# A change to a kernel

A Trainium2 kernel in raw Bass for eight cores. Each change is traced through the code before it is run; then its result is given, and at the end why.

## The inputs

From the reference program:

~~~python
D_MODEL = 2048
BATCH = 4
SEQ = 2048
DEPTH = 1
DEC_BATCH = 128
DEC_SEQ = 4
D_A = D_MODEL // 2
D_B = D_MODEL - D_A
DK = 128
H_A = D_A // DK
DV = D_A // H_A
CONV_W = 3
N_META = 16
CHUNK = 64
D_FF = -(-8 * D_MODEL // (3 * 256)) * 256
ALPHA = (2 * DEPTH) ** 0.25
BETA = (8 * DEPTH) ** -0.25
LN_EPS = 1e-5
RMS_EPS = 1e-6
N_IN = 2 * H_A * DK + 2 * H_A * DV + 3 * D_B
def setup_inputs(seed: int = 0) -> dict:
    key = jax.random.key(seed)
    ks = jax.random.split(key, 24)
    nrm = lambda i, shape: jax.random.normal(ks[i], shape, jnp.float32)
    col_scale = jnp.concatenate([
        jnp.ones((2 * H_A * DK,)),
        jnp.full((H_A * DV,), BETA),
        jnp.ones((H_A * DV + 2 * D_B,)),
        jnp.full((D_B,), BETA),
    ]).astype(jnp.float32)
    return {
        "x_prompt": nrm(0, (BATCH, SEQ, D_MODEL)),
        "x_sample": nrm(1, (DEC_BATCH, DEC_SEQ, D_MODEL)),
        "state_hgrn": 0.5 * nrm(2, (DEPTH, DEC_BATCH, H_A, DK, DV)),
        "state_conv": nrm(3, (DEPTH, DEC_BATCH, CONV_W - 1, D_B)),
        "meta_tokens": nrm(4, (N_META, D_MODEL)),
        "ln0_g": 1.0 + 0.02 * nrm(5, (D_MODEL,)),
        "ln0_b": 0.02 * nrm(6, (D_MODEL,)),
        "w_in": nrm(7, (DEPTH, D_MODEL, N_IN)) * D_MODEL ** -0.5 * col_scale,
        "b_f": 0.1 * nrm(8, (DEPTH, H_A * DK)),
        "lb_param": 0.1 * nrm(9, (DEPTH + 1, H_A * DK)),
        "gnorm_g": 1.0 + 0.02 * nrm(10, (DEPTH, H_A * DV)),
        "conv_w": nrm(11, (DEPTH, CONV_W, D_B)) * CONV_W ** -0.5,
        "w_o": nrm(12, (DEPTH, D_MODEL, D_MODEL)) * D_MODEL ** -0.5 * BETA,
        "ln1_g": 1.0 + 0.02 * nrm(13, (DEPTH, D_MODEL)),
        "ln1_b": 0.02 * nrm(14, (DEPTH, D_MODEL)),
        "w_gate": nrm(15, (DEPTH, D_MODEL, D_FF)) * D_MODEL ** -0.5,
        "w_up": nrm(16, (DEPTH, D_MODEL, D_FF)) * D_MODEL ** -0.5,
        "w_down": nrm(17, (DEPTH, D_FF, D_MODEL)) * D_FF ** -0.5 * BETA,
        "ln2_g": 1.0 + 0.02 * nrm(18, (DEPTH, D_MODEL)),
        "ln2_b": 0.02 * nrm(19, (DEPTH, D_MODEL)),
    }
~~~

## The kernel

This version passes the check below. Parts that the changes do not touch are left out, as marked.

~~~python
import os
import numpy as np
from contextlib import ExitStack
import concourse.bass as bass
import concourse.mybir as mybir
from concourse.bass_utils import run_bass_kernel_spmd
F32 = mybir.dt.float32
BF16 = mybir.dt.bfloat16
AF = mybir.ActivationFunctionType
ALU = mybir.AluOpType
D = 2048
KC = 16
NH = 8
# ... lines 14 to 18 left out
TO = 1090
OC = 2
SC = 1026
TP = 1040
NSLOT = 3
# ... lines 24 to 30 stand in the diff
C_ID = 0
C_MASK = 128
C_SMASK = 256
C_SEL = 320
C_FLAG = 336
C_ONES = 337
NCONST = 337 + 128
NLN = 18
NFG = 11
# ... lines 40 to 52 left out
class Sig:
    def __init__(self, sem, keys, step=1):
        self.sem = sem
        self.at = {k: step * (i + 1) for i, k in enumerate(keys)}
    def part(self, first, n):
# ... lines 58 to 63 stand in the diff
        units.append(("col", 256, "w_in", 1024 + 256 * u))
    for u in range(4):
        units.append(("col", 256, "w_in", 2048 + 256 * u))
    for H in range(2):
        for i in range(4):
            h = 4 * H + i
            units.append(("col", 128, "w_in", 1024 + 128 * h))
            units.append(("col", 128, "w_in", 128 * h))
        for u in range(2):
            units.append(("col", 256, "w_in", 2048 + 512 * H + 256 * u))
        for u in range(2):
            units.append(("col", 256, "w_in", 3072 + 512 * H + 256 * u))
        for j in range(4 * H, 4 * H + 4):
            units.append(("col", 128, "w_in", 5120 + 128 * j))
            units.append(("col", 128, "w_in", 6144 + 128 * j))
# ... lines 79 to 90 stand in the diff
U_H = [8, 32]
U_WO = 56
U_F = 64
U_GROWN = 66
GROWN_ORDER = [3, 4, 0, 1, 2]
def unit_slot(u):
    return u % NSLOT if u < U_GROWN else GROWN_ORDER[(u - U_GROWN) % 5]
def unit_uses():
    fills, last, out = {}, {}, []
# ... lines 100 to 103 left out
        last[s] = u
    return out
UNIT_USES = unit_uses()
def build_nc():
    nc = bass.Bass("TRN2", target_bir_lowering=False)
    def din(name, shape):
        return nc.dram_tensor(name, shape, F32, kind="ExternalInput").ap()
    def dout(name, shape):
        return nc.dram_tensor(name, shape, F32, kind="ExternalOutput").ap()
    xo = din("xo", [1024, D]); xs = din("xs", [66, D]); xp = din("xp", [TP, D])
    sh = din("sh", [16, NH, 128, 128]); scin_d = din("sc", [32, 1024])
# ... lines 115 to 125 left out
    with es:
        def sb(name, shape, dt=F32):
            return es.enter_context(nc.sbuf_tensor(name, shape, dt))
        arA = sb("arA", [128, KC * TO], BF16)
# ... lines 130 to 133 left out
        misc = sb("misc", [128, 5120], F32)
# ... lines 135 to 146 left out
        C2s = sb("C2s", [128, NH, 16], F32)
        mvs = sb("mvs", [128, 9, 2], F32)
        stt_ = [sb("stt%d" % i, [128, 4, 6], F32) for i in range(4)]
        mv_ = [sb("mv%d" % i, [128, 2], F32) for i in range(4)]
        sm_ = [sb("sm%d" % i, [128, 4], F32) for i in range(4)]
        ulast = sb("ulast", [128, 8, 2], F32)
        ps = es.enter_context(nc.psum_tensor("ps", [128, 8, 512], F32))
# ... lines 154 to 157 left out
        hT = xnT
# ... lines 159 to 169 left out
        g2 = arC[:, DOFF:DOFF + 4 * TO].rearrange("p (h t) -> p h t", h=4)
        EOFF = DOFF + 4360
        tt = [arC[:, EOFF + i * TO:EOFF + (i + 1) * TO] for i in range(4)]
        katok = tt[0][:, 0:512].bitcast(BF16).rearrange("p (h k) -> p h k", h=NH)
        tmpS = tt[3][:, 0:1024].rearrange("p (h v) -> p h v", h=NH)
        resid = [arC[:, 2048 * j:2048 * (j + 1)] for j in range(8)] + [rsamp[:]]
        Sin = [misc[:, 512 * i:512 * (i + 1)].rearrange("p (h v) -> p h v", h=4) for i in range(4)]
# ... lines 177 to 185 stand in the diff
        gsq = misc[:, 3584:4096]
        gon = misc[:, 4096:4608]
        scT = misc[:, 4608:4864].rearrange("p (j s) -> p j s", j=8)
        ulast_s = misc[:, 4864:5120].rearrange("p (j s) -> p j s", j=8)
        grs = rsamp[:, 0:512]
# ... lines 191 to 197 left out
        cout2 = misc[:2, 2560:3584]
# ... lines 199 to 201 left out
        sel = cst[:, C_SEL:C_SEL + 16]
        flag = cst[:, C_FLAG:C_FLAG + 1]
        ones = cst[:, C_ONES:C_ONES + 128]
        bfneg = cols[:, 0:8]; oml = cols[:, 8:16]; omlf = cols[:, 16:24]; gn = cols[:, 24:32]
        cw = cols[:, 32:56].rearrange("p (j i) -> p j i", i=3)
        noml = cols[:, 56:64]
        g0c = cols[:, 64:80]; b0c = cols[:, 80:96]; g1c = cols[:, 96:112]; b1c = cols[:, 112:128]
# ... lines 209 to 215 stand in the diff
            if kind == "col":
                return flat[:, 0:KC * width].rearrange("p (k c) -> p k c", k=KC)
            return flat.rearrange("p (k c) -> p k c", k=2)
        def sem(name):
            return es.enter_context(nc.semaphore(name))
        def sig(name, keys, step=1):
            return Sig(sem(name), list(keys), step)
        heads = range(NH)
        hh2 = [(h, f) for h in range(NH) for f in range(2)]
        gla9 = [(H, c) for H in range(2) for c in range(9)]
        gla8 = [(H, c) for H in range(2) for c in range(8)]
        samp = [(H, j) for H in range(2) for j in range(16)]
        bar = sem("bar")
        ld_cst = sem("ld_cst"); ld_vec = sem("ld_vec"); ld_sc = sem("ld_sc")
        vec_t = sem("vec_t"); vec_c = sem("vec_c"); lb_d = sem("lb_d"); lb_a = sem("lb_a"); omlf_d = sem("omlf_d")
# ... lines 231 to 237 stand in the diff
        pz_b = sig("pz_b", heads); pz_d = sig("pz_d", heads); pz_e = sig("pz_e", heads)
        pz_ka = sig("pz_ka", heads); pz_c = sig("pz_c", heads)
        pv_fm = sig("pv_fm", range(18)); pv_ev = sig("pv_ev", range(18))
        ps_t = sig("ps_t", range(9)); ps_ka = sig("ps_ka", range(9)); ps_kv = sig("ps_kv", range(9))
        ps_tm = sig("ps_tm", range(9)); ps_S = sig("ps_S", range(9))
        z_fm = sig("z_fm", heads); q_fm = sig("q_fm", heads)
        z_sg = sig("z_sg", hh2); z_ln = sig("z_ln", hh2); z_b = sig("z_b", hh2); z_d = sig("z_d", hh2)
        z_e = sig("z_e", hh2); z_ka = sig("z_ka", hh2); q_si = sig("q_si", hh2); q_e = sig("q_e", hh2)
        q_a = sig("q_a", hh2); q_eb = sig("q_eb", hh2); q_b = sig("q_b", hh2)
        v_fm = sig("v_fm", gla9); v_ev = sig("v_ev", gla9)
        g_fm = sig("g_fm", heads); g_si = sig("g_si", heads); g_mg = sig("g_mg", heads)
# ... lines 249 to 255 left out
        a_tm = sig("a_tm", gla8); a_S = sig("a_S", gla8); a_r = sig("a_r", gla9); a_lg = sig("a_lg", gla9)
        a_rs = sig("a_rs", gla9); a_on = sig("a_on", gla9); a_out = sig("a_out", gla9)
        a_si = sig("a_si", range(2)); a_ks = sig("a_ks", range(2))
        st_sp = sem("st_sp")
        ld_si = [sem("ld_si%d" % i) for i in range(4)]
        si_b = sig("si_b", samp); si_o = sig("si_o", samp)
        f_t1 = sem("f_t1"); f_c1 = sem("f_c1"); f_t2 = sem("f_t2"); f_c2 = sem("f_c2"); st_c = sem("st_c")
        ld_A = sem("ld_A"); ld_B = sem("ld_B"); ln_sc = sig("ln_sc", range(2))
        ld_r = [sem("ld_r%d" % i) for i in range(9)]
        r_n = sig("r_n", range(9)); r_g = sig("r_g", range(9)); r_b = sig("r_b", range(9))
# ... lines 266 to 279 stand in the diff
            unit_done[u] = (pz_fm, 2 * u + 1)
            unit_done[U_V + u] = (pv_fm, 9 * (u // 2) + 8)
        for H in range(2):
            for i in range(4):
                unit_done[U_H[H] + 2 * i] = (z_fm, 4 * H + i)
                unit_done[U_H[H] + 2 * i + 1] = (q_fm, 4 * H + i)
                unit_done[U_H[H] + 12 + 3 * i] = (c_fm, 4 * H + i)
                unit_done[U_H[H] + 13 + 3 * i] = (x_fm, 4 * H + i)
                unit_done[U_H[H] + 14 + 3 * i] = (b_fm, 4 * H + i)
            for i in range(2):
                unit_done[U_H[H] + 8 + i] = (v_fm, (H, 8))
# ... lines 291 to 301 stand in the diff
        def w_wait(e, u):
            e.wait_ge(w_ld[unit_slot(u)], 16 * (UNIT_USES[u][0] + 1))
        xsrc = [xp[c0:c0 + R, :] for c0, R in PRE_TILES] + [xo[128 * j:128 * (j + 1), :] for j in range(8)] + [xs[:, :]]
        rsrc = [xo[128 * j:128 * (j + 1), :] for j in range(8)] + [xs[0:64, :]]
        ydst = [y_own[128 * j:128 * (j + 1), :] for j in range(8)] + [y_samp[:, :]]
        def tensor_program(e):
            def fm(wv, cb, xT, groups, banks):
                ins = None
                for k in range(KC):
                    for gi, (c0, c1) in enumerate(groups):
# ... lines 312 to 327 left out
            def ln0_T(t):
                e.wait_ge(ln_xn.sem, ln_xn.at[t])
# ... lines 330 to 347 left out
            for h in range(NH):
                u = h // 2
                w_wait(e, u)
                if h > 0:
                    e.wait_ge(pz_sg.sem, pz_sg.at[h - 1])
                fm(unit_view(u), 128 * (h % 2), xnT_pre, PRE_GROUPS, [0, 1, 2]).then_inc(pz_fm.sem)
# ... lines 354 to 358 left out
            for half in range(2):
                for ti, (c0, R) in enumerate(PRE_TILES):
                    n = 9 * half + ti
                    if ti == 0:
                        w_wait(e, U_V + 2 * half)
                        w_wait(e, U_V + 2 * half + 1)
                    if n >= 3:
                        e.wait_ge(pv_ev.sem, pv_ev.at[n - 3])
                    v_tile([unit_view(U_V + 2 * half), unit_view(U_V + 2 * half + 1)], xnT_pre, c0, R, n % 3).then_inc(pv_fm.sem)
# ... lines 368 to 385 left out
            barrier(e, 1)
# ... lines 387 to 464 left out
            for H in range(2):
                b = U_H[H]
                for i in range(4):
                    h = 4 * H + i
                    w_wait(e, b + 2 * i)
# ... lines 470 to 474 left out
                    fm(unit_view(b + 2 * i), 0, xnT, OWN_GROUPS, [0, 1, 2]).then_inc(z_fm.sem)
                    w_wait(e, b + 2 * i + 1)
                    if i > 0:
                        e.wait_ge(q_si.sem, q_si.at[(h - 1, 1)])
                    fm(unit_view(b + 2 * i + 1), 0, xnT, OWN_GROUPS, [3, 4, 5]).then_inc(q_fm.sem)
                w_wait(e, b + 8)
                w_wait(e, b + 9)
                for ti, (c0, R) in enumerate(OWN_TILES):
                    if ti >= 2:
                        e.wait_ge(v_ev.sem, v_ev.at[(H, ti - 2)])
                    v_tile([unit_view(b + 8), unit_view(b + 9)], xnT, c0, R, 6 + ti % 2).then_inc(v_fm.sem)
                for i in range(4):
                    h = 4 * H + i
                    if i % 2 == 0:
                        w_wait(e, b + 10 + i // 2)
# ... lines 490 to 495 left out
                    fm(unit_view(b + 10 + i // 2), 128 * (i % 2), xnT, OWN_GROUPS, [0, 1, 2] if i % 2 == 0 else [3, 4, 5]).then_inc(g_fm.sem)
# ... lines 497 to 499 left out
                for jj in range(4):
                    j = 4 * H + jj
                    w_wait(e, b + 12 + 3 * jj)
                    if jj > 0:
                        e.wait_ge(b_y.sem, b_y.at[j - 1])
                    fm(unit_view(b + 12 + 3 * jj), 0, xnT, OWN_GROUPS, [0, 1, 2]).then_inc(c_fm.sem)
                    gla_piece(H, 3 * jj + 1)
                    w_wait(e, b + 13 + 3 * jj)
                    e.wait_ge(c_ev.sem, c_ev.at[j])
                    fm(unit_view(b + 13 + 3 * jj), 0, xnT, OWN_GROUPS, [0, 1, 2]).then_inc(x_fm.sem)
                    gla_piece(H, 3 * jj + 2)
                    w_wait(e, b + 14 + 3 * jj)
                    e.wait_ge(x_u.sem, x_u.at[j])
                    fm(unit_view(b + 14 + 3 * jj), 0, xnT, OWN_GROUPS, [0, 1, 2]).then_inc(b_fm.sem)
# ... lines 514 to 523 left out
            barrier(e, 2)
            for n in range(8):
                w_wait(e, U_WO + n)
# ... lines 527 to 536 left out
            for t, (c0, R) in enumerate(OWN_TILES):
                e.wait_ge(n_xn.sem, n_xn.at[t])
                if t >= 2:
                    e.wait_ge(n_ea.sem, n_ea.at[t - 2])
                    e.wait_ge(n_ed.sem, n_ed.at[t - 2])
                ln_transposes(resid[t], R, 4 * (t % 2)).then_inc(n_T.sem)
            barrier(e, 3)
            def samp_kv(j):
                e.wait_ge(u_km.sem, u_km.at[j])
                if j > 0:
                    e.wait_ge(u_S.sem, u_S.at[j - 1])
                for h in range(NH):
# ... lines 549 to 589 stand in the diff
            def rstd(sm, mv, R, mv_sig, lg_sig, rs_sig, t):
                e.wait_ge(mv_sig.sem, mv_sig.at[t])
                act(sm[:R, 2:3], mv[:R, 1:2], AF.Ln, bias=LN_EPS).then_inc(lg_sig.sem)
                e.wait_ge(lg_sig.sem, lg_sig.at[t])
                act(sm[:R, 0:1], sm[:R, 2:3], AF.Exp, scale=-0.5).then_inc(rs_sig.sem)
            def ln0_norm(t):
                q, R = t % 4, LN_ROWS[t]
                xt = xst[ln_slot(t)]
                rstd(sm_[q], mv_[q], R, ln_mv, ln_lg, ln_rs, t)
                e.wait_ge(ln_nb.sem, ln_nb.at[t])
                act(xt[:R], xt[:R], AF.Identity, scale=sm_[q][:R, 0:1], bias=sm_[q][:R, 1:2]).then_inc(ln_xn.sem)
            def ln_evac(dstT, pieces, b0, gc, bc):
                ins = None
                for kb in range(KC):
                    if (kb // 4) % 2 == 0:
                        for (r0, nr, c0) in pieces:
                            o = (kb % 4) * 128 + r0
                            ins = act(dstT[:, kb, c0:c0 + nr], ps[:, b0 + kb // 4, o:o + nr], AF.Identity,
                                      scale=gc[:, kb:kb + 1], bias=bc[:, kb:kb + 1])
# ... lines 609 to 624 left out
            act(scT.rearrange("p j s -> p (j s)"), ps[:, 0, 0:256], AF.Copy).then_inc(sct_a)
# ... lines 626 to 631 left out
            for h in range(NH):
# ... lines 633 to 643 left out
                act(tt[1][:, 16:TP], tt[0][:, 16:TP], AF.Ln, scale=nomlf[:, h:h + 1], bias=1.0).then_inc(pz_ln.sem)
                e.wait_ge(pz_d.sem, pz_d.at[h])
                act(tt[3][:, 0:TP], tt[1][:, 0:TP], AF.Exp, scale=-1.0).then_inc(pz_e.sem)
# ... lines 647 to 655 left out
            for half in range(2):
                for ti, (c0, R) in enumerate(PRE_TILES):
                    n = 9 * half + ti
                    e.wait_ge(pv_fm.sem, pv_fm.at[n])
                    act(v_pre[:R, ti, 512 * half:512 * half + 512], ps[:R, n % 3, 0:512], AF.Copy).then_inc(pv_ev.sem)
                    if half == 1:
# ... lines 662 to 666 left out
                        act(katok[:R].rearrange("p h k -> p (h k)"), psb[:R, 3, 0:1024], AF.Copy).then_inc(ps_ka.sem)
            barrier(e, 1)
            def split_evac(dst, banks, h, func, done, **kw):
                act(dst[:, 0:512], ps[:, banks[0], 0:512], func, **kw)
                act(dst[:, 512:514], ps[:, banks[1], 0:2], func, **kw).then_inc(done.sem)
                act(dst[:, 514:1024], ps[:, banks[1], 2:512], func, **kw)
                act(dst[:, 1024:1090], ps[:, banks[2], 0:66], func, **kw).then_inc(done.sem)
            def head(H, i):
# ... lines 675 to 679 left out
                for hf, (a0, a1) in enumerate(HALVES):
                    e.wait_ge(z_sg.sem, z_sg.at[(h, hf)])
                    act(tt[1][:, a0:a1], tt[0][:, a0:a1], AF.Ln, scale=noml[:, h:h + 1], bias=1.0).then_inc(z_ln.sem)
# ... lines 683 to 690 left out
                    act(tt[3][:, a0:a1], tt[1][:, a0:a1], AF.Exp, scale=-1.0).then_inc(z_e.sem)
# ... lines 692 to 694 left out
                for hf, (a0, a1) in enumerate(HALVES):
                    act(tt[3][:, a0:a1], tt[1][:, a0:a1], AF.Exp).then_inc(q_e.sem)
                    e.wait_ge(q_a.sem, q_a.at[(h, hf)])
                    act(tt[3][:, a0:a1], tt[2][:, a0:a1], AF.Exp).then_inc(q_eb.sem)
            def state_copy(H, c):
# ... lines 700 to 703 left out
                act(Sb[:, hs, :], Sf[:, hs, :], AF.Copy).then_inc(s_cp.sem)
            def piece_A(H, c):
# ... lines 706 to 709 left out
                act(gkatok[q][:R, :, :].rearrange("p h k -> p (h k)"), psb[:R, 3, 0:512], AF.Copy).then_inc(a_gk.sem)
# ... lines 711 to 716 left out
            def piece_C(H, c):
# ... lines 718 to 721 left out
                act(grs[:, 0:ncol], ps[:, 4, 0:ncol], AF.Ln, scale=1.0 / 128.0, bias=RMS_EPS).then_inc(a_lg.sem)
                e.wait_ge(a_lg.sem, a_lg.at[(H, c)])
                act(grs[:, 0:ncol], grs[:, 0:ncol], AF.Exp, scale=-0.5).then_inc(a_rs.sem)
            def samp_copy(H, j):
                sl, n = j % 4, 16 * H + j
                e.wait_ge(ld_si[sl], 16 * (n // 4 + 1))
                if n >= 4:
                    e.wait_ge(si_o.sem, n - 3)
                act(Sjb[sl], Sin[sl], AF.Copy).then_inc(si_b.sem)
# ... lines 731 to 756 left out
            for H in range(2):
                for i in range(4):
                    head(H, i)
                for ti, (c0, R) in enumerate(OWN_TILES):
                    e.wait_ge(v_fm.sem, v_fm.at[(H, ti)])
                    act(v_tok[:R, ti, 0:512], ps[:R, 6 + ti % 2, 0:512], AF.Copy).then_inc(v_ev.sem)
# ... lines 763 to 770 left out
                for jj in range(4):
# ... lines 772 to 782 left out
                    act(ulast_s[:, j, :].rearrange("p (s t) -> p s t", t=2),
                        tt[2][:, 0:96].rearrange("p (s t) -> p s t", t=6)[:, :, 4:6], AF.Copy).then_inc(x_ul.sem)
                    gla_piece(H, 3 * jj + 3)
            e.wait_ge(f_t1, 1)
            act(cout2, ps[:2, 0:2, :].rearrange("p b c -> p (b c)"), AF.Copy).then_inc(f_c1)
            e.wait_ge(f_t2, 1)
            act(cout, ps[:32, 2:4, :].rearrange("p b c -> p (b c)"), AF.Copy).then_inc(f_c2)
            barrier(e, 2)
            for t, (c0, R) in enumerate(OWN_TILES):
                e.wait_ge(ld_r[t], 16)
                act(resid[t][:R], resid[t][:R], AF.Identity, scale=mvs[:R, t, 0:1], bias=mvs[:R, t, 1:2]).then_inc(r_n.sem)
            for t in range(10):
                if t < 9:
# ... lines 796 to 798 left out
                    act(resid[t][:R], resid[t][:R], AF.Identity, scale=sm_[q][:R, 0:1], bias=sm_[q][:R, 1:2]).then_inc(n_xn.sem)
                if t > 0:
                    c0, R = OWN_TILES[t - 1]
                    e.wait_ge(n_T.sem, n_T.at[t - 1])
                    ln_evac(hT, [(0, R, c0)], 4 * ((t - 1) % 2), g1c, b1c).then_inc(n_ea.sem)
            barrier(e, 3)
            def silu_gate(m):
                n = H_GROUPS[m % 3][1] - H_GROUPS[m % 3][0]
                e.wait_ge(f_gu.sem, f_gu.at[m])
                if m >= 2:
                    e.wait_ge(f_ac.sem, f_ac.at[m - 2])
                act(sgt[m % 2][:, 0:n], ps[:, 0 if m % 2 == 0 else 2, 0:n], AF.Silu).then_inc(f_sg.sem)
            for m in range(12 * NFG):
                silu_gate(m)
# ... lines 813 to 820 stand in the diff
            def scalar(out, in0, s1, op0, s2=None, op1=None):
                if op1 is None:
                    return e.tensor_scalar(out=out, in0=in0, scalar1=s1, scalar2=None, op0=op0)
                return e.tensor_scalar(out=out, in0=in0, scalar1=s1, scalar2=s2, op0=op0, op1=op1)
            def fused(out, in0, s, in1, op0, op1):
                return e.scalar_tensor_tensor(out=out, in0=in0, scalar=s, in1=in1, op0=op0, op1=op1)
            def stats(src, R, q, t, bn_sig, mv_sig):
                for i in range(4):
                    ins = e.bn_stats(out=stt_[q][:R, i, :], in_=src[:R, i * 512:(i + 1) * 512])
                ins.then_inc(bn_sig.sem)
                e.wait_ge(bn_sig.sem, bn_sig.at[t])
                e.bn_aggr(out=mv_[q][:R, :], in_=stt_[q][:R].rearrange("p a b -> p (a b)")).then_inc(mv_sig.sem)
            def neg_mean(R, q, t, mv_sig, rs_sig, nb_sig):
                e.wait_ge(mv_sig.sem, mv_sig.at[t])
                e.wait_ge(rs_sig.sem, rs_sig.at[t])
                fused(sm_[q][:R, 1:2], mv_[q][:R, 0:1], -1.0, sm_[q][:R, 0:1], ALU.mult, ALU.mult).then_inc(nb_sig.sem)
            def ln0_stats(t):
# ... lines 838 to 841 left out
                if t >= 9:
                    e.wait_ge(ln_nb.sem, ln_nb.at[t])
# ... lines 844 to 883 left out
            for h in range(NH):
# ... lines 885 to 890 left out
                e.tensor_tensor_scan(out=tt[2][:, 0:TP], data0=mask_pre[:, :], data1=tt[1][:, 0:TP],
                                     initial=0.0, op0=ALU.mult, op1=ALU.add).then_inc(pz_b.sem)
# ... lines 893 to 896 left out
                tensor(d3, b3, b3[:, :, 64:65].broadcast_to([128, 8, 128]), ALU.subtract).then_inc(pz_d.sem)
# ... lines 898 to 904 left out
            for ti, (c0, R) in enumerate(PRE_TILES):
# ... lines 906 to 914 left out
                tensor(tmpS, pv, C1p[:, :, ti:ti + 1].broadcast_to([128, NH, 128]), ALU.mult).then_inc(ps_tm.sem)
                e.wait_ge(ps_tm.sem, ps_tm.at[ti])
                tensor(Sf[:], Sf[:], tmpS, ALU.add).then_inc(ps_S.sem)
            barrier(e, 1)
            def head(H, i):
                h = 4 * H + i
                for hf, (a0, a1) in enumerate(HALVES):
# ... lines 922 to 925 left out
                    e.tensor_tensor_scan(out=tt[2][:, a0:a1], data0=mask_own[:, a0:a1], data1=tt[1][:, a0:a1], initial=0.0,
                                         op0=ALU.mult, op1=ALU.add).then_inc(z_b.sem)
# ... lines 928 to 936 left out
                    tensor(do, bo, bo[:, :, 64:65].broadcast_to([128, 4, 128]), ALU.subtract).then_inc(z_d.sem)
                    e.wait_ge(z_e.sem, z_e.at[(h, hf)])
                    fused(ka[:, i, a0:a1], tt[0][:, a0:a1], oml[:, h:h + 1], tt[3][:, a0:a1], ALU.mult, ALU.mult).then_inc(z_ka.sem)
                for hf, (a0, a1) in enumerate(HALVES):
                    e.wait_ge(q_si.sem, q_si.at[(h, hf)])
                    e.wait_ge(q_e.sem, q_e.at[(h, hf)])
                    tensor(qa[:, i, a0:a1], tt[0][:, a0:a1], tt[3][:, a0:a1], ALU.mult).then_inc(q_a.sem)
                    e.wait_ge(q_eb.sem, q_eb.at[(h, hf)])
                    tensor(qb[:, i, a0:a1], tt[0][:, a0:a1], tt[3][:, a0:a1], ALU.mult).then_inc(q_b.sem)
            def piece_A(H, c):
# ... lines 947 to 950 left out
                if c < 8:
                    tensor(gATm[q][:, :, :], ps[:, 4, :].rearrange("p (h t) -> p h t", h=4),
                           maskT.rearrange("p (o t) -> p o t", o=1).broadcast_to([128, 4, 128]), ALU.mult).then_inc(a_m.sem)
                else:
                    e.wait_ge(a_o.sem, a_o.at[(H, 7)])
                    tensor(gATm[0][:64, :, 0:64], ps[:64, 4, 0:256].rearrange("p (h t) -> p h t", h=4),
                           smask[:64, :].rearrange("p (o t) -> p o t", o=1).broadcast_to([64, 4, 64]), ALU.mult).then_inc(a_m.sem)
            def piece_B(H, c):
# ... lines 959 to 962 left out
                tensor(Sf[:, hs, :], Sf[:, hs, :], C2o[:, hs, c:c + 1].broadcast_to([128, 4, 128]), ALU.mult).then_inc(a_sm.sem)
                e.wait_ge(a_kv.sem, a_kv.at[(H, c)])
                tensor(gtmp[:, :, :], ps[:, 7, :].rearrange("p (h v) -> p h v", h=4),
                       C1o[:, hs, c:c + 1].broadcast_to([128, 4, 128]), ALU.mult).then_inc(a_tm.sem)
                e.wait_ge(a_tm.sem, a_tm.at[(H, c)])
                tensor(Sf[:, hs, :], Sf[:, hs, :], gtmp[:, :, :], ALU.add).then_inc(a_S.sem)
# ... lines 969 to 999 left out
            for H in range(2):
# ... lines 1001 to 1008 left out
                for jj in range(4):
# ... lines 1010 to 1028 left out
                    fused(cv[:, 0:1024], U[:, 1:1025], cw[:, j, 1:2], cv[:, 0:1024], ALU.mult, ALU.add).then_inc(x_t2.sem)
# ... lines 1030 to 1033 left out
                    fused(cvs, Us[:, :, 1:5], cw[:, j, 1:2], cvs, ALU.mult, ALU.add).then_inc(x_s1.sem)
                    e.wait_ge(x_s1.sem, x_s1.at[j])
                    fused(cvs, Us[:, :, 0:4], cw[:, j, 0:1], cvs, ALU.mult, ALU.add).then_inc(x_cv.sem)
# ... lines 1037 to 1043 left out
            barrier(e, 2)
            def scale_ln(k):
                e.wait_ge(ld_A, 16 * (k + 1))
                scalar(lnA, lnA, ALPHA, ALU.mult)
                e.wait_ge(ld_B, 16 * (k + 1))
                scalar(lnB, lnB, ALPHA, ALU.mult).then_inc(ln_sc.sem)
            scale_ln(0)
            e.wait_ge(ln_sc.sem, ln_sc.at[0])
            for t, (c0, R) in enumerate(OWN_TILES):
                rt = resid[t]
                e.wait_ge(r_n.sem, r_n.at[t])
                tensor(rt[:R], rt[:R], lnA[:R], ALU.mult).then_inc(r_g.sem)
                e.wait_ge(r_g.sem, r_g.at[t])
                tensor(rt[:R], rt[:R], lnB[:R], ALU.add).then_inc(r_b.sem)
            scale_ln(1)
            e.wait_ge(r_b.sem, r_b.at[8])
            for m in range(72):
                n, t = m // 9, m % 9
                R = OWN_TILES[t][1]
                rs = resid[t][:R, 256 * n:256 * (n + 1)]
                e.wait_ge(wo_fm.sem, wo_fm.at[m])
                tensor(rs, rs, ps[:R, m % 4, 0:256], ALU.add).then_inc(wo_ad.sem)
            e.wait_ge(ln_sc.sem, ln_sc.at[1])
            for t in range(10):
                if t < 9:
                    q, R = t % 4, OWN_TILES[t][1]
                    e.wait_ge(wo_ad.sem, wo_ad.at[63 + t])
                    stats(resid[t], R, q, t, n_bn, n_mv)
                    neg_mean(R, q, t, n_mv, n_rs, n_nb)
                if t > 0:
                    c0, R = OWN_TILES[t - 1]
                    rt = resid[t - 1]
                    e.wait_ge(n_T.sem, n_T.at[t - 1])
                    ln_evac(hT, [(0, R, c0)], 4 * ((t - 1) % 2), g1c, b1c).then_inc(n_ed.sem)
# ... lines 1078 to 1123 stand in the diff
                    kind, width, name, o = UNITS[u]
                    fills, last = UNIT_USES[u]
                    if last is not None:
                        done, key = unit_done[last]
                        e.wait_ge(done.sem, done.at[key])
                    src = mats[name][:, o:o + width] if kind == "col" else mats[name][o:o + 256, :]
                    e.dma_start(out=unit_view(u), in_=src.rearrange("(k p) c -> p k c", p=128)).then_inc(w_ld[unit_slot(u)], 16)
# ... lines 1131 to 1140 left out
            for t, (c0, R) in enumerate(OWN_TILES):
                e.wait_ge(n_g.sem, n_g.at[t])
                if t == 0:
                    e.wait_ge(ln_sc.sem, ln_sc.at[1])
                e.tensor_tensor(out=resid[t][:R], in0=resid[t][:R], in1=lnB[:R], op=ALU.add).then_inc(n_b.sem)
# ... lines 1146 to 1152 stand in the diff
            for t in range(NLN):
                before = ln_prev_in_slot(t)
                if before:
                    e.wait_ge(ln_T.sem, ln_T.at[before[-1]])
                e.dma_start(out=xst[ln_slot(t)][:LN_ROWS[t]], in_=xsrc[t]).then_inc(ld_x[ln_slot(t)], 16)
            barrier(e, 1)
            for H in range(2):
                for j in range(16):
# ... lines 1161 to 1166 left out
                    e.dma_start(out=Sin[j % 4], in_=sh[j, 4 * H:4 * H + 4].rearrange("h k v -> k h v")).then_inc(ld_si[j % 4], 16)
# ... lines 1168 to 1173 left out
            barrier(e, 2)
            e.dma_start(out=lnA, in_=ln0_g.partition_broadcast(128)).then_inc(ld_A, 16)
            e.dma_start(out=lnB, in_=ln0_b.partition_broadcast(128)).then_inc(ld_B, 16)
            for t, (c0, R) in enumerate(OWN_TILES):
                e.dma_start(out=resid[t][:R], in_=rsrc[t]).then_inc(ld_r[t], 16)
            e.wait_ge(r_b.sem, r_b.at[8])
            e.dma_start(out=lnA, in_=ln1_g.partition_broadcast(128)).then_inc(ld_A, 16)
# ... lines 1181 to 1205 stand in the diff
                tensor_program(e)
            @block.scalar
            def _(e):
                scalar_program(e)
            @block.vector
# ... lines 1211 to 1231 left out
def kernel(x_prompt, x_sample, state_hgrn, state_conv, meta_tokens, ln0_g, ln0_b,
# ... lines 1233 to 1244 left out
    for c in range(8):
        seq, half = c // 2, c % 2
# ... lines 1247 to 1267 left out
    R = res.results
# ... lines 1269 to 1274 left out
    for c in range(8):
        seq, half = c // 2, c % 2
# ... lines 1277 to 1284 left out
~~~

## The check

Each version is built for the chip and then run in the instruction-level simulator with its race detector on. The run must end, and the outputs must be finite and agree with the reference within bounds. A version can fail by a data race, a semaphore race, a deadlock, NaN or inf, wrong values, a read of memory that it has not written, or a refusal by the build. The simulator fills memory that was never written with NaN and refuses most reads of bytes that still belong to an earlier tile. The race detector takes semaphore waits and drains, with what follows from them, as order. Queue order serves between TensorE's matmuls and transposes, except in the row-tile case below; on another engine it does not order a compute instruction's write after an earlier compute instruction's read, whatever the distance. It also counts as data races, when nothing orders them, two engines on one PSUM bank and 32-partition quadrant, reads included; two matmuls from different row tiles of one tiling mode into one bank and quadrant; and two Pool instructions in which different Q7 cores both read or both write the same 16 partitions, the cores being counted from each operand's start partition. A wait on an engine's compute instruction covers its earlier compute instructions. Most reads of SBUF or PSUM bytes last written under another tensor's name are refused, padding included.

## Change 1, to the kernel above

~~~diff
--- before.py
+++ after.py
@@ -24,7 +24,7 @@
 SLOTW = 4096
 OWN_GROUPS = [(0, 512), (512, 1024), (1024, 1090)]
 PRE_GROUPS = [(0, 512), (512, 1024), (1024, 1040)]
-H_GROUPS = [(2, 514), (514, 1026), (1026, 1090)]
+H_GROUPS = [(2, 365), (365, 728), (728, 1090)]
 OWN_TILES = [(OC + 128 * j, 128) for j in range(8)] + [(SC, 64)]
 PRE_TILES = [(0, 16)] + [(16 + 128 * j, 128) for j in range(8)]
 HALVES = [(0, 514), (514, TO)]
@@ -58,6 +58,26 @@
         p = Sig(self.sem, ())
         p.at = {i: self.at[first + i] for i in range(n)}
         return p
+def ffn_steps():
+    steps = [("gu", 0, 0), ("gu", 0, 1)]
+    for g in range(1, NFG):
+        steps.append(("gu", g, 0))
+        if g < NFG - 1:
+            steps.append(("dn", g - 1, 0))
+        else:
+            steps.append(("dn", NFG - 3, 0))
+        steps.append(("gu", g, 1))
+    steps.append(("dn", NFG - 1, 0))
+    return steps
+FFN_STEPS = ffn_steps()
+LN2_PARTS = [[(0, 2048)]] * 8 + [[(0, 1024), (1024, 2048)]]
+N_DN = 36 * (NFG - 1)
+def dn_first(g):
+    return 36 * g if g < NFG - 1 else 36 * (NFG - 2)
+def dn_tile(x, last):
+    return (x % 4, x // 4) if last else (x // 9, x % 9)
+def dn_bank(m):
+    return 4 + m % 2 if m < 72 else 4 + m % 4
 def weight_units():
     units = []
     for u in range(4):
@@ -79,12 +99,14 @@
             units.append(("col", 128, "w_in", 4096 + 128 * j))
     for n in range(8):
         units.append(("col", 256, "w_o", 256 * n))
-    for g in range(NFG):
-        for u in range(2):
+    for kind, g, u in FFN_STEPS:
+        if kind == "gu":
             units.append(("col", 256, "w_gate", 512 * g + 256 * u))
             units.append(("col", 256, "w_up", 512 * g + 256 * u))
-        for u in range(2):
-            units.append(("row", 2048, "w_down", 512 * g + 256 * u))
+        else:
+            for gg in ([g] if g < NFG - 1 else [NFG - 2, NFG - 1]):
+                for v in range(2):
+                    units.append(("row", 2048, "w_down", 512 * gg + 256 * v))
     return units
 UNITS = weight_units()
 U_V = 4
@@ -177,9 +199,8 @@
         Sjb = [misc[:, 2048 + 256 * i:2048 + 256 * (i + 1)].bitcast(BF16).rearrange("p (h v) -> p h v", h=4) for i in range(4)]
         lnA = misc[:, 0:2048]; lnB = misc[:, 2048:4096]
         sgt = [misc[:, 4096:4608], misc[:, 4608:5120]]
-        actT = arA[:, 0:4 * TO].rearrange("p (k t) -> p k t", k=4)
-        XS3 = 4 * TO + 2 * SLOTW
-        Sin3 = [arA[:, XS3 + 2048 * i:XS3 + 2048 * (i + 1)].bitcast(F32).rearrange("p (h v) -> p h v", h=NH) for i in range(2)]
+        actT = [arA[:, 4 * TO * i:4 * TO * (i + 1)].rearrange("p (k t) -> p k t", k=4) for i in range(2)]
+        Sin3 = [misc[:, 1024 * i:1024 * (i + 1)].rearrange("p (h v) -> p h v", h=NH) for i in range(4)]
         km3 = Sf[:].rearrange("p h v -> p (h v)")[:, 0:512].bitcast(BF16).rearrange("p (h k) -> p h k", h=NH)
         ks_all = mask_pre[:, 0:1024].rearrange("p (h k) -> p h k", h=NH)
         vecs = misc[:, 3584:3712]
@@ -209,7 +230,7 @@
         bfr = cols[:, 128:136]
         nomlf = cols[:, 136:144]
         slot_mem = [slots[:, i, :] for i in range(NSLOT)] + \
-                   [arA[:, 4 * TO + i * SLOTW:4 * TO + (i + 1) * SLOTW] for i in range(2)]
+                   [arA[:, 8 * TO + i * SLOTW:8 * TO + (i + 1) * SLOTW] for i in range(2)]
         def unit_view(u):
             kind, width, _, _ = UNITS[u]
             flat = slot_mem[unit_slot(u)]
@@ -231,7 +252,7 @@
         cols_d = sem("cols_d"); masks = sem("masks"); sct_t = sem("sct_t"); sct_a = sem("sct_a"); sf0 = sem("sf0")
         ld_x = [sem("ld_x%d" % i) for i in range(4)]
         ln_bn = sig("ln_bn", range(NLN + 18)); ln_mv = sig("ln_mv", range(NLN + 18)); ln_lg = sig("ln_lg", range(NLN + 18))
-        ln_rs = sig("ln_rs", range(NLN + 18)); ln_nb = sig("ln_nb", range(NLN + 18)); ln_xn = sig("ln_xn", range(NLN + 18))
+        ln_rs = sig("ln_rs", range(NLN + 18)); ln_nb = sig("ln_nb", range(NLN + 18)); ln_xn = sig("ln_xn", range(NLN + 19))
         ln_T = sig("ln_T", range(NLN)); ln_ea = sig("ln_ea", range(NLN)); ln_ed = sig("ln_ed", range(NLN))
         w_ld = [sem("w_ld%d" % i) for i in range(5)]
         pz_fm = sig("pz_fm", heads); pz_sg = sig("pz_sg", heads); pz_ln = sig("pz_ln", heads)
@@ -266,14 +287,14 @@
         wo_fm = sig("wo_fm", range(72)); wo_ad = sig("wo_ad", range(72))
         n_bn = ln_bn.part(NLN, 9); n_mv = ln_mv.part(NLN, 9); n_lg = ln_lg.part(NLN, 9); n_rs = ln_rs.part(NLN, 9)
         n_nb = ln_nb.part(NLN, 9); n_xn = ln_xn.part(NLN, 9); n_T = sig("n_T", range(9)); n_ea = sig("n_ea", range(9))
-        n_ed = sig("n_ed", range(9)); n_gs = sig("n_gs", range(18)); n_bs = sig("n_bs", range(18)); n_g = n_gs.part(0, 9); n_b = n_bs.part(0, 9)
-        gu = range(12 * NFG); dn = range(36 * NFG)
+        n_ed = sig("n_ed", range(9)); n_gs = sig("n_gs", range(19)); n_bs = sig("n_bs", range(17)); y_bl = sig("y_bl", range(2)); y_ag = sig("y_ag", range(9)); n_g = n_gs.part(0, 9); n_b = n_bs.part(0, 9)
+        gu = range(12 * NFG); dn = range(N_DN)
         f_gu = sig("f_gu", gu); f_sg = sig("f_sg", gu); f_ac = sig("f_ac", gu)
         f_dn = sig("f_dn", dn); f_ad = sig("f_ad", dn)
-        ld_s3 = [sem("ld_s3%d" % i) for i in range(2)]; st_s3 = [sem("st_s3%d" % i) for i in range(2)]
+        ld_s3 = [sem("ld_s3%d" % i) for i in range(4)]; st_s3 = [sem("st_s3%d" % i) for i in range(4)]; st_y2 = [sem("st_y2%d" % i) for i in range(2)]
         u_km = sig("u_km", range(16)); u_kv = sig("u_kv", range(16)); u_de = sig("u_de", range(16)); u_S = sig("u_S", range(16))
         y_bn = ln_bn.part(NLN + 9, 9); y_mv = ln_mv.part(NLN + 9, 9); y_lg = ln_lg.part(NLN + 9, 9); y_rs = ln_rs.part(NLN + 9, 9)
-        y_nb = ln_nb.part(NLN + 9, 9); y_xn = ln_xn.part(NLN + 9, 9); y_g = n_gs.part(9, 9); y_b = n_bs.part(9, 9)
+        y_nb = ln_nb.part(NLN + 9, 9); y_xn = ln_xn.part(NLN + 9, 10); y_g = n_gs.part(9, 10); y_b = n_bs.part(9, 8)
         st_y = sem("st_y")
         unit_done = {}
         for u in range(4):
@@ -291,11 +312,17 @@
                 unit_done[U_H[H] + 10 + i] = (g_fm, 4 * H + 2 * i + 1)
         for n in range(8):
             unit_done[U_WO + n] = (wo_fm, 9 * n + 8)
-        for g in range(NFG):
-            for u in range(4):
-                unit_done[U_F + 6 * g + u] = (f_gu, 12 * g + 6 * (u // 2) + 5)
-            for u in range(2):
-                unit_done[U_F + 6 * g + 4 + u] = (f_dn, 36 * g + 35)
+        ffn_unit = {}
+        u = U_F
+        for kind, g, half in FFN_STEPS:
+            ffn_unit[(kind, g, half)] = u
+            if kind == "gu":
+                n, done = 2, (f_gu, 12 * g + 6 * half + 5)
+            else:
+                n, done = (2 if g < NFG - 1 else 4), (f_dn, dn_first(g) + 35)
+            for i in range(n):
+                unit_done[u + i] = done
+            u += n
         def barrier(e, k):
             e.drain().then_inc(bar, 1)
             e.wait_ge(bar, 4 * k)
@@ -549,41 +576,54 @@
                     ins = e.matmul(ps[:, 6 + h // 4, (h % 4) * 128:(h % 4 + 1) * 128], lhsT=km3[:64, h, :],
                                    rhs=vs_all[:64, h * 128:(h + 1) * 128], start=True, stop=True)
                 ins.then_inc(u_kv.sem)
-            for g in range(NFG):
-                for u in range(2):
-                    ug = U_F + 6 * g + 2 * u
-                    w_wait(e, ug)
-                    w_wait(e, ug + 1)
-                    gw, uw = unit_view(ug), unit_view(ug + 1)
-                    for bb in range(2):
-                        for gi, (c0, c1) in enumerate(H_GROUPS):
-                            m = 12 * g + 6 * u + 3 * bb + gi
-                            gb, ub = (0, 1) if m % 2 == 0 else (2, 3)
-                            if m >= 2:
-                                e.wait_ge(f_ac.sem, f_ac.at[m - 2])
-                            for k in range(KC):
-                                e.matmul(ps[:, gb, 0:c1 - c0], lhsT=gw[:, k, 128 * bb:128 * (bb + 1)], rhs=hT[:, k, c0:c1],
-                                         start=(k == 0), stop=(k == KC - 1))
-                            for k in range(KC):
-                                ins = e.matmul(ps[:, ub, 0:c1 - c0], lhsT=uw[:, k, 128 * bb:128 * (bb + 1)], rhs=hT[:, k, c0:c1],
-                                               start=(k == 0), stop=(k == KC - 1))
-                            ins.then_inc(f_gu.sem)
-                            if m % 2 == 0 and m < 32:
-                                samp_kv(m // 2)
-                ud = U_F + 6 * g + 4
-                w_wait(e, ud)
-                w_wait(e, ud + 1)
+            def gate_up(g, u):
+                ug = ffn_unit[("gu", g, u)]
+                w_wait(e, ug)
+                w_wait(e, ug + 1)
+                gw, uw = unit_view(ug), unit_view(ug + 1)
+                for bb in range(2):
+                    for gi, (c0, c1) in enumerate(H_GROUPS):
+                        m = 12 * g + 6 * u + 3 * bb + gi
+                        gb = 2 * (m % 2)
+                        if m >= 2:
+                            e.wait_ge(f_ac.sem, f_ac.at[m - 2])
+                        for k in range(KC):
+                            e.matmul(ps[:, gb, 0:c1 - c0], lhsT=gw[:, k, 128 * bb:128 * (bb + 1)], rhs=hT[:, k, c0:c1],
+                                     start=(k == 0), stop=(k == KC - 1))
+                        for k in range(KC):
+                            ins = e.matmul(ps[:, gb + 1, 0:c1 - c0], lhsT=uw[:, k, 128 * bb:128 * (bb + 1)], rhs=hT[:, k, c0:c1],
+                                           start=(k == 0), stop=(k == KC - 1))
+                        ins.then_inc(f_gu.sem)
+                        if m % 2 == 0 and m < 32:
+                            samp_kv(m // 2)
+            def down(g):
+                last = g == NFG - 1
+                ud = ffn_unit[("dn", g, 0)]
+                chunks = [(g - 1, kc) for kc in range(4)] if last else []
+                chunks += [(g, kc) for kc in range(4)]
+                for i in range(len(chunks) // 2):
+                    w_wait(e, ud + i)
                 e.wait_ge(f_ac.sem, f_ac.at[12 * g + 11])
                 for x in range(36):
-                    m = 36 * g + x
-                    n, t = (x // 9, x % 9) if g < NFG - 1 else (x % 4, x // 4)
+                    m = dn_first(g) + x
+                    n, t = dn_tile(x, last)
                     c0, R = OWN_TILES[t]
-                    if m >= 2:
+                    if m == 74:
+                        e.wait_ge(u_S.sem, u_S.at[15])
+                    if m >= 4:
+                        e.wait_ge(f_ad.sem, f_ad.at[m - 2 if m < 74 else m - 4])
+                    elif m >= 2:
                         e.wait_ge(f_ad.sem, f_ad.at[m - 2])
-                    for kc in range(4):
-                        ins = e.matmul(ps[:R, 4 + m % 2, :], lhsT=actT[:, kc, c0:c0 + R],
-                                       rhs=unit_view(ud + kc // 2)[:, kc % 2, 512 * n:512 * (n + 1)], start=(kc == 0), stop=(kc == 3))
+                    for i, (gg, kc) in enumerate(chunks):
+                        ins = e.matmul(ps[:R, dn_bank(m), :], lhsT=actT[gg % 2][:, kc, c0:c0 + R],
+                                       rhs=unit_view(ud + i // 2)[:, i % 2, 512 * n:512 * (n + 1)],
+                                       start=(i == 0), stop=(i == len(chunks) - 1))
                     ins.then_inc(f_dn.sem)
+            for kind, g, u in FFN_STEPS:
+                if kind == "gu":
+                    gate_up(g, u)
+                else:
+                    down(g)
         def scalar_program(e):
             def act(out, in_, func, scale=1.0, bias=0.0):
                 return e.activation(out=out, in_=in_, func=func, bias=bias, scale=scale)
@@ -813,8 +853,12 @@
             for t in range(9):
                 q, R = t % 4, OWN_TILES[t][1]
                 rstd(sm_[q], mv_[q], R, y_mv, y_lg, y_rs, t)
+                e.wait_ge(y_rs.sem, y_rs.at[t])
+                act(sm_[q][:R, 1:2], sm_[q][:R, 3:4], AF.Copy, scale=sm_[q][:R, 0:1]).then_inc(y_nb.sem)
                 e.wait_ge(y_nb.sem, y_nb.at[t])
-                act(resid[t][:R], resid[t][:R], AF.Identity, scale=sm_[q][:R, 0:1], bias=sm_[q][:R, 1:2]).then_inc(y_xn.sem)
+                for a0, a1 in LN2_PARTS[t]:
+                    act(resid[t][:R, a0:a1], resid[t][:R, a0:a1], AF.Identity,
+                        scale=sm_[q][:R, 0:1], bias=sm_[q][:R, 1:2]).then_inc(y_xn.sem)
         def vector_program(e):
             def tensor(out, in0, in1, op):
                 return e.tensor_tensor(out=out, in0=in0, in1=in1, op=op)
@@ -1078,46 +1122,75 @@
                     tensor(rt[:R], rt[:R], lnA[:R], ALU.mult).then_inc(n_g.sem)
             barrier(e, 3)
             def samp_state(j):
-                sl = j % 2
+                sl = j % 4
+                if j > 0:
+                    e.wait_ge(u_kv.sem, u_kv.at[j - 1])
+                scalar(km3[:64], ks_all[:64, :, :], sel[:64, j:j + 1], ALU.mult).then_inc(u_km.sem)
+                e.wait_ge(ld_s3[sl], 16 * (j // 4 + 1))
+                tensor(Sin3[sl], Sin3[sl], C2s[:, :, j:j + 1].broadcast_to([128, NH, 128]), ALU.mult).then_inc(u_de.sem)
                 e.wait_ge(u_kv.sem, u_kv.at[j])
                 e.wait_ge(u_de.sem, u_de.at[j])
                 tensor(Sin3[sl], Sin3[sl], ps[:, 6:8, :].rearrange("p b (h v) -> p (b h) v", v=128), ALU.add).then_inc(u_S.sem)
-            for g in range(NFG):
-                for x in range(12):
+            def gate_up(g, u):
+                for x in range(6 * u, 6 * u + 6):
                     m = 12 * g + x
                     c0, c1 = H_GROUPS[m % 3]
-                    ub = 1 if m % 2 == 0 else 3
                     e.wait_ge(f_sg.sem, f_sg.at[m])
-                    if x == 0 and g > 0:
-                        e.wait_ge(f_dn.sem, f_dn.at[36 * g - 1])
-                    tensor(actT[:, x // 3, c0:c1], sgt[m % 2][:, 0:c1 - c0], ps[:, ub, 0:c1 - c0], ALU.mult).then_inc(f_ac.sem)
+                    if x == 0 and g >= 2:
+                        e.wait_ge(f_dn.sem, f_dn.at[dn_first(g - 2) + 35])
+                    tensor(actT[g % 2][:, x // 3, c0:c1], sgt[m % 2][:, 0:c1 - c0], ps[:, 2 * (m % 2) + 1, 0:c1 - c0],
+                           ALU.mult).then_inc(f_ac.sem)
                     if m % 2 == 0 and m < 32:
-                        j = m // 2
-                        sl = j % 2
-                        if j > 0:
-                            e.wait_ge(u_kv.sem, u_kv.at[j - 1])
-                        scalar(km3[:64], ks_all[:64, :, :], sel[:64, j:j + 1], ALU.mult).then_inc(u_km.sem)
-                        e.wait_ge(ld_s3[sl], 16 * (j // 2 + 1))
-                        tensor(Sin3[sl], Sin3[sl], C2s[:, :, j:j + 1].broadcast_to([128, NH, 128]), ALU.mult).then_inc(u_de.sem)
-                        samp_state(j)
+                        samp_state(m // 2)
+            def add_down(m, n, t):
+                R = OWN_TILES[t][1]
+                rs = resid[t][:R, 512 * n:512 * (n + 1)]
+                e.wait_ge(f_dn.sem, f_dn.at[m])
+                tensor(rs, rs, ps[:R, dn_bank(m), :], ALU.add).then_inc(f_ad.sem)
+            def ln2_stats(m, n, t):
+                R = OWN_TILES[t][1]
+                e.wait_ge(f_ad.sem, f_ad.at[m])
+                return e.bn_stats(out=stt_[t % 4][:R, n, :], in_=resid[t][:R, n * 512:(n + 1) * 512])
+            def ln2_gain(t):
+                R = OWN_TILES[t][1]
+                for i, (a0, a1) in enumerate(LN2_PARTS[t]):
+                    e.wait_ge(y_xn.sem, y_xn.at[t + i])
+                    tensor(resid[t][:R, a0:a1], resid[t][:R, a0:a1], lnA[:R, a0:a1], ALU.mult).then_inc(y_g.sem)
+            def down(g):
+                if g > 0:
+                    e.wait_ge(f_ad.sem, f_ad.at[dn_first(g) - 1])
                 for x in range(36):
-                    m = 36 * g + x
-                    n, t = (x // 9, x % 9) if g < NFG - 1 else (x % 4, x // 4)
-                    R = OWN_TILES[t][1]
-                    rs = resid[t][:R, 512 * n:512 * (n + 1)]
-                    e.wait_ge(f_dn.sem, f_dn.at[m])
-                    if g > 0:
-                        e.wait_ge(f_ad.sem, f_ad.at[36 * g - 1])
-                    tensor(rs, rs, ps[:R, 4 + m % 2, :], ALU.add).then_inc(f_ad.sem)
-                    if g == NFG - 1 and n == 3:
-                        rt, q = resid[t], t % 4
-                        e.wait_ge(f_ad.sem, f_ad.at[m])
-                        stats(rt, R, q, t, y_bn, y_mv)
-                        neg_mean(R, q, t, y_mv, y_rs, y_nb)
-                        if t == 0:
-                            e.wait_ge(ld_A, 48)
-                        e.wait_ge(y_xn.sem, y_xn.at[t])
-                        tensor(rt[:R], rt[:R], lnA[:R], ALU.mult).then_inc(y_g.sem)
+                    n, t = dn_tile(x, False)
+                    add_down(dn_first(g) + x, n, t)
+            def down_last():
+                first = dn_first(NFG - 1)
+                e.wait_ge(f_ad.sem, f_ad.at[first - 1])
+                e.wait_ge(ld_A, 48)
+                for t in range(9):
+                    q, R, m = t % 4, OWN_TILES[t][1], first + 4 * t
+                    add_down(m, 0, t)
+                    for n in range(1, 4):
+                        add_down(m + n, n, t)
+                        ln2_stats(m + n - 1, n - 1, t)
+                    ln2_stats(m + 3, 3, t).then_inc(y_bn.sem)
+                    if t > 0:
+                        ln2_gain(t - 1)
+                    e.wait_ge(y_bn.sem, y_bn.at[t])
+                    e.bn_aggr(out=mv_[q][:R, :], in_=stt_[q][:R].rearrange("p a b -> p (a b)")).then_inc(y_ag.sem)
+                    e.wait_ge(y_ag.sem, y_ag.at[t])
+                    scalar(sm_[q][:R, 3:4], mv_[q][:R, 0:1], -1.0, ALU.mult).then_inc(y_mv.sem)
+                ln2_gain(8)
+                e.wait_ge(ld_B, 48)
+                for i, (a0, a1) in enumerate(LN2_PARTS[8]):
+                    e.wait_ge(y_g.sem, y_g.at[8 + i])
+                    tensor(resid[8][:64, a0:a1], resid[8][:64, a0:a1], lnB[:64, a0:a1], ALU.add).then_inc(y_bl.sem)
+            for kind, g, u in FFN_STEPS:
+                if kind == "gu":
+                    gate_up(g, u)
+                elif g < NFG - 1:
+                    down(g)
+                else:
+                    down_last()
         def gpsimd_program(e):
             def load_units(a, b):
                 for u in range(a, b):
@@ -1146,7 +1219,7 @@
             e.wait_ge(bar, 12)
             load_units(U_GROWN, len(UNITS))
             e.wait_ge(ld_B, 48)
-            for t, (c0, R) in enumerate(OWN_TILES):
+            for t, (c0, R) in enumerate(OWN_TILES[:8]):
                 e.wait_ge(y_g.sem, y_g.at[t])
                 e.tensor_tensor(out=resid[t][:R], in0=resid[t][:R], in1=lnB[:R], op=ALU.add).then_inc(y_b.sem)
         def sync_program(e):
@@ -1181,25 +1254,28 @@
             e.dma_start(out=lnB, in_=ln1_b.partition_broadcast(128)).then_inc(ld_B, 16)
             e.wait_ge(n_g.sem, n_g.at[8])
             e.wait_ge(n_b.sem, n_b.at[8])
+            barrier(e, 3)
+            for j in range(18):
+                if j < 16:
+                    if j >= 4:
+                        e.wait_ge(st_s3[j % 4], 16 * (j // 4))
+                    e.dma_start(out=Sin3[j % 4], in_=sh[j].rearrange("h k v -> k h v")).then_inc(ld_s3[j % 4], 16)
+                if j >= 2:
+                    e.wait_ge(u_S.sem, u_S.at[j - 2])
+                    e.dma_start(out=s_s[j - 2].rearrange("h k v -> k h v"), in_=Sin3[(j - 2) % 4]).then_inc(st_s3[(j - 2) % 4], 16)
+            for i in range(4):
+                e.wait_ge(st_s3[i], 64)
             e.dma_start(out=lnA, in_=ln2_g.partition_broadcast(128)).then_inc(ld_A, 16)
             e.dma_start(out=lnB, in_=ln2_b.partition_broadcast(128)).then_inc(ld_B, 16)
-            barrier(e, 3)
-            for j in range(16):
-                sl = j % 2
-                if j >= 2:
-                    e.wait_ge(st_s3[sl], 16 * (j // 2))
-                e.dma_start(out=Sin3[sl], in_=sh[j].rearrange("h k v -> k h v")).then_inc(ld_s3[sl], 16)
-                if j >= 1:
-                    e.wait_ge(u_S.sem, u_S.at[j - 1])
-                    e.dma_start(out=s_s[j - 1].rearrange("h k v -> k h v"), in_=Sin3[1 - sl]).then_inc(st_s3[1 - sl], 16)
-            e.wait_ge(u_S.sem, u_S.at[15])
-            e.dma_start(out=s_s[15].rearrange("h k v -> k h v"), in_=Sin3[1]).then_inc(st_s3[1], 16)
-            for t, (c0, R) in enumerate(OWN_TILES):
+            for t in range(8):
                 e.wait_ge(y_b.sem, y_b.at[t])
-                e.dma_start(out=ydst[t], in_=resid[t][:R]).then_inc(st_y, 16)
-            e.wait_ge(st_s3[0], 128)
-            e.wait_ge(st_s3[1], 128)
-            e.wait_ge(st_y, 144)
+                e.dma_start(out=ydst[t], in_=resid[t]).then_inc(st_y, 16)
+            for i, (a0, a1) in enumerate(LN2_PARTS[8]):
+                e.wait_ge(y_bl.sem, y_bl.at[i])
+                e.dma_start(out=y_samp[:, a0:a1], in_=resid[8][:64, a0:a1]).then_inc(st_y2[i], 16)
+            e.wait_ge(st_y, 128)
+            e.wait_ge(st_y2[0], 16)
+            e.wait_ge(st_y2[1], 16)
         with nc.Block() as block:
             @block.tensor
             def _(e):
~~~

### Trace

1. Hunks in order.
 - `H_GROUPS` becomes (2,365),(365,728),(728,1090): widths 363, 363, 362.
 - `ffn_steps`, `dn_first`, `dn_tile`, `dn_bank`, `N_DN = 360`: a new FFN order, with the last two down passes merged.
 - `weight_units` follows `FFN_STEPS`.
 - `actT` becomes two buffers; `Sin3` moves to misc with four slots; the grown slots move to 8*TO.
 - Signals: `ln_xn` NLN+19, `n_gs` 19, `n_bs` 17, `y_bl`, `y_ag`, `st_s3` ×4, `st_y2`.
 - `unit_done` and `ffn_unit` are rebuilt.
 - Tensor, scalar, vector, gpsimd and sync programs change in the FFN tail.

2. Step list. NFG=11: gu0,0; gu0,1; for g=1..9: gu g,0; dn g-1; gu g,1; for g=10: gu 10,0; dn 8 (NFG-3=8); gu 10,1; dn 10. At g=9 the step is dn 8, because 9 < 10. At g=10 it is `steps.append(("dn", NFG - 3, 0))`, again dn 8? Checking: for g=9, `g < NFG - 1` is 9<10, true, so dn 8 is appended; for g=10, dn 8 would be appended a second time. Does the diff do that? As printed, yes: `steps.append(("dn", g - 1, 0))` for g=1..9 yields dn 0..8, and the else branch yields dn 8 again. `down(10)` uses chunks of groups 9 and 10.

3. What does a second dn 8 do? `ffn_unit[("dn",8,0)]` is overwritten by the second position, so both calls of `down(8)` in the tensor program use the later `ud`. Units: gu 4 per group; U_F=64. Groups 0: u 64..67. Each g=1..9 takes 2+2+2=6: g=1 68..73, so g=9 is 116..121, with gu 9,0 at 116-117, dn 8 at 118-119, gu 9,1 at 120-121. g=10: gu 122-123, dn 8 again 124-125, gu 126-127, dn 10 128..131. First `down(8)` thus waits for `w_wait(e, 124)`, not 118.

4. Can unit 124 load before the first `down(8)` runs? Slots: from U_GROWN=66, slot = GROWN_ORDER[(u-66)%5]. Unit 124: 58%5=3, order index 3 gives slot 1. Its earlier occupant in that slot is 119 (53%5=3). `last` for 124 is 119 and `unit_done[119]` = `(f_dn, dn_first(8)+35)` = f_dn.at[288+35=323]. So the load of 124 waits for f_dn key 323, that is 324 increments. Those come from `ins.then_inc(f_dn.sem)` in `down`, 36 per call; calls dn 0..7 give 288 increments, and the first `down(8)` supplies 289..324.

5. The tensor queue reaches the first `down(8)` after gu 9,0 with f_dn at 288 and executes `w_wait(e, ud)` with ud=124: `e.wait_ge(w_ld[unit_slot(u)], 16*(UNIT_USES[u][0]+1))`. Is UNIT_USES's fill count for 124 one higher than for 119? Lines 100-103 are partly left out, but `fills, last` with `last[s] = u` counts fills per slot, and the passing code relies on it. So the tensor queue needs the fill of unit 124, whose DMA is issued only after f_dn reaches 324, which the tensor queue has not produced. The gpsimd `load_units` loop waits `e.wait_ge(done.sem, done.at[key])` in unit order. A cycle: tensor waits for w_ld of slot 1, gpsimd waits for f_dn ≥ 324.

6. Does gpsimd even stop earlier? Unit 123 (57%5=2, slot 0) follows 118, whose done key is also f_dn 323, so the gpsimd queue halts at unit 123 already. Units 120-122 wait on earlier ones: 120 (54%5=4, slot 2) follows 115, gu 8,1; 121 follows 116 and 122 follows 117, both gu 9,0, f_gu key 12*9+5=113, issued before `down(8)`. So loads reach 122 and stop. No other program increments `f_dn`. This closes the cycle.

7. Checking the reading of the loop bound once more: `for g in range(1, NFG)` covers 1..10, `if g < NFG - 1` is g<10. At g=10 a plain `g - 1` would be 9, whose down pass is deferred to the merged last; the else branch uses NFG-3 = 8 instead. NFG=11 stands in the kernel. At g=9 the if-branch is dn 8. The duplicate is therefore real.8. The places before that point.
 - `actT` 2×4360 and two slots of 4096 end at 8720+8192=16912, below KC*TO=17440.
 - `Sin3` covers misc 0..4095 and `sgt` starts at 4096. The `lnA`/`lnB` readers finish by `n_g` and `n_b` key 8, which sync waits for ahead of `barrier(e, 3)`, and the ln2 loads follow `e.wait_ge(st_s3[i], 64)`.
 - `Sin3` reuse at j=4 waits `st_s3[0]` ≥ 16, the first store; at j=15, slot 3 needs 48.
 - `actT` group g≥2 waits for `dn_first(g - 2) + 35`, its previous readers.
 - Banks: m<72 uses 4 and 5. m=74 takes bank 6 after `u_S.at[15]`, and each reuse waits f_ad of the prior user: 72→70, 76→72. Bank 6 holds only `samp_kv` results before that, and the last is issued at gate trip m=30.
 - 363 fp32 columns fit one 2 KiB bank, which the Trainium skill requires of one matmul output.

9. The other queues at the stop: vector's first `down(8)` waits for f_dn 289, which never comes; scalar waits for f_gu of gu 9,1; sync waits for `y_b`. None of them feeds `w_ld` or `f_dn`, so the cycle of step 5 cannot be broken from outside.

10. Weighing. The race candidates before the stop closed with named waits. The repeated `("dn", 8, 0)` step makes the dictionary point the first call at units 124-125, whose slots are still owned by 118-119 until that very call finishes. This holds on every schedule. The forecast is a deadlock, met in the first `down(8)` with tensor waiting on `w_ld` and gpsimd on `f_dn`.

Verdict before the run: it deadlocks (chance of passing: 3 in 100).

### Result

The version deadlocked.

~~~text
DeadlockException: Deadlock detected!
simulate(): machine quiescent with 5 timeline(s) still parked — deadlock:
  Core 0: PE waits for PL, PL waits for PE.
  Core 0: PE is stuck at I-12180 (EventSemaphore, just after kernel.py:594): w_ld1 (Sem128) is 528 and must be >= 544. PL I-18429 (DMACopy, kernel.py:1203) would add 16, but comes 3 instructions after I-18426, where PL is stuck; 1 more instruction would add to it.
  Core 0: PL is stuck at I-18426 (EventSemaphore, just before kernel.py:1203): f_dn (Sem234) is 288 and must be >= 324. PE I-12187 (Matmult, kernel.py:618) would add 1, but comes 7 instructions after I-12180, where PE is stuck; 107 more instructions would add to it.
  Core 0: DVE is stuck at I-17766 (EventSemaphore, just before kernel.py:864): f_dn (Sem234) is 288 and must be >= 289. PE I-12187 (Matmult, kernel.py:618) would add 1, but comes 7 instructions after I-12180, where PE is stuck; 107 more instructions would add to it.
  Core 0: ACT is stuck at I-15145 (EventSemaphore, just before kernel.py:629): f_gu (Sem231) is 114 and must be >= 115. PE I-12397 (Matmult, kernel.py:594) would add 1, but comes 217 instructions after I-12180, where PE is stuck; 17 more instructions would add to it.
  Core 0: SP is stuck at I-18653 (EventSemaphore, just before kernel.py:1272): n_bs (Sem228) is 9 and must be >= 10. PL I-18446 (TensorTensor, kernel.py:1224) would add 1, but comes 20 instructions after I-18426, where PL is stuck; 7 more instructions would add to it.
~~~

## Trying a fix

Steps 2 to 6 found it: the else branch repeats `("dn", 8, 0)`, so `ffn_unit` sends PE to unit 124, `w_ld1` 528 against 544, while PL needs `f_dn` 324 against 288. Group 9 belongs to the merged last pass, so the repeated step must go, not be renumbered.

~~~diff
--- before.py
+++ after.py
@@ -65,6 +65,4 @@
         if g < NFG - 1:
             steps.append(("dn", g - 1, 0))
-        else:
-            steps.append(("dn", NFG - 3, 0))
         steps.append(("gu", g, 1))
     steps.append(("dn", NFG - 1, 0))
~~~

Down passes 0 to 8 now run once each, and the merged pass takes results 324 to 359, matching `N_DN = 360`. Its units become 126 to 129; their slots were last used by 121 to 124, all released by gate/up steps that precede it. The risk is the LN2 tail and the split sample store, which the deadlock hid; their counts of 10, 8 and 2 agree, and `stt_`, `mv_` and `sm_` reuse is covered by waits. Chance of passing: 88 in 100.

The patched version passed the check.

The run confirms that the FFN order, the merged last pass and the LN2 tail run through and meet the bounds; the patched version was not run on a chip. Taking out the `else` branch cures the fault: it adds no wait and gives up nothing of the change, as the other down steps keep their places. The other hunks were tested only together, so none is proven by itself.

## Why change 1 failed

A unit number in `ffn_unit` is good only while each step occurs once: `ffn_unit[(kind, g, half)] = u` keeps the last entry, whereas the load loop walks the units in order. Here the first `down(8)`, sent to the later entry, asks for a fill queued behind its own completion. Before the change the tensor program and the `unit_done` table both took the unit from `U_F + 6 * g + 4`, so each group had a single answer. The cycle is in the kernel's own waits, so a chip would hang too (not run); the Trainium skill's page on debugging hangs lists unsatisfiable waits as a cause.

The trace in hindsight. The forecast before the first run was right: step 2 found the repeated step and steps 3 to 6 turned it into the cycle. The DMA that sits 3 instructions past the halt confirms unit 123 as the place where gpsimd stops.

Step 10 is false in "units 124-125, whose slots are still owned by 118-119": unit 124 follows 119 in slot 1, but unit 125 is in slot 2 ((125-66)%5 = 4), last held by 120; 118 is followed by 123.

Step 5 leaned on left-out lines for the fill count; 544/16 = 34 against 528/16 = 33 settles it. Step 9's forecast of the other queues matches the message. The patched version passed, so the places that step 8 closed, and the tail that the deadlock hid, held no second fault that the check reports.

To carry over. When a list of steps is generated and a dictionary maps each step to its weight units, expand the list for the last trips and check that every key occurs once: a repeated key silently points the earlier call at later units, whose loads can wait for that very call.
